# A change to a kernel

A Trainium2 kernel in raw Bass. Each change is traced through the code before it is run; then its result is given, and at the end why.

## The inputs

From the reference program:

~~~python
D_MODEL = 2048
BATCH = 1
SEQ = 256
DEPTH = 1
GLA_HEADS = 4
GLA_KW = D_MODEL // 2
GLA_VW = D_MODEL
GLA_DK = GLA_KW // GLA_HEADS
GLA_DV = GLA_VW // GLA_HEADS
GATE_RANK = 16
GATE_NORM = 16.0
CHUNK = 64
CONV_W = D_MODEL
CONV_K = 3
FFN_HIDDEN = 4 * D_MODEL
EPS = 1e-6
_WIDTHS = (GLA_KW, GLA_KW, GLA_VW, GLA_VW, GATE_RANK, CONV_W, CONV_W, CONV_W, D_MODEL, D_MODEL)
IN_COLS = GLA_KW * 2 + GLA_VW * 2 + GATE_RANK + CONV_W * 3 + D_MODEL * 2
HEAD_DIM = 64
MIX_WIDTH = D_MODEL
N_HEADS_A = (MIX_WIDTH // 2) // HEAD_DIM
N_HEADS_B = (MIX_WIDTH // 2) // HEAD_DIM
WIDTH_A = N_HEADS_A * HEAD_DIM
WIDTH_B = N_HEADS_B * HEAD_DIM
IN_WIDTH = 4 * WIDTH_A + 4 * WIDTH_B
DILATED_CONFIGS = ((128, 1), (512, 4), (2048, 16))
NUM_BUCKETS = 32
T5_MAX_DISTANCE = 1024
GRID_W = 64
NA_ROWS = 8
NA_COLS = 16
NA_COL_BLOCKS = GRID_W // NA_COLS
NA_KEY_COLS = 2 * NA_COLS
DEEPNORM_ALPHA = (2.0 * DEPTH) ** 0.25
DEEPNORM_BETA = (8.0 * DEPTH) ** -0.25
LN_EPS = 1e-5
def setup_inputs(seed=0):
    out = dict(first_inputs(seed))
    for name, value in second_inputs(seed + 1).items():
        if name != "x":
            out[name + "_2"] = value
    return out
def setup_inputs(seed=0):
    import zlib
    import numpy as np
    out = dict(_drawn_inputs(seed))
    spreads = {}
    factors = {'b_gate': 8.0,
     'g_gla_norm': 8.0,
     'g_ffn': 3.442,
     'g_final': 2.777,
     't5_bias_2': 8.0,
     'na_rpb_2': 5.137,
     'ln_bias_2': 2.84}
    for name, (base, spread) in spreads.items():
        noise = np.random.default_rng([zlib.crc32(name.encode()), seed]).standard_normal(out[name].shape)
        drawn = base * np.exp(spread * noise) if base else spread * noise
        out[name] = jnp.asarray(drawn.astype(out[name].dtype))
    for name, factor in factors.items():
        out[name] = (out[name] * factor).astype(out[name].dtype)
    return out
~~~

## The kernel

This version passes the check below. Parts that the changes do not touch are left out, as marked.

~~~python
import numpy as np
import concourse.bass as bass
from concourse import mybir
from contextlib import ExitStack
D = 2048
EPS = 1e-6
LN_EPS = 1e-5
ALPHA = 2.0 ** 0.25
G_MIX, B_GATE, G_GLA, G_FFN, G_FIN = 0, 16, 24, 28, 44
UNITS = ([("q", j) for j in range(2)] + [("k", j) for j in range(2)] + [("v", j) for j in range(4)]
         + [("ga", j) for j in range(4)] + [("r", j) for j in range(4)] + [("ya", j) for j in range(4)]
         + [(n, j) for j in range(4) for n in ("cc", "cx", "cb")]
         + [("gb", j) for j in range(4)] + [("yb", j) for j in range(4)] + [("wo", j) for j in range(4)]
         + [(n, 4 * q + j) for q in range(4) for n in ("up", "down") for j in range(4)]
         + [(n, g) for g in range(4) for n in ("q2", "k2", "v2")]
         + [("y", g) for g in range(4)] + [("out", j) for j in range(4)])
UI = {key: u for u, key in enumerate(UNITS)}
NS = 4 * len(UNITS)
LATER = {"q": ("turn_qk",), "k": ("turn_qk",), "r": ("turn_r",), "cx": ("shift", "none", "conv0", "conv1"), "cb": ("turn_cb",),
         "yb": ("turn_yb",), "wo": ("turn_wo",), "up": ("turn_up",), "q2": ("none", "turn_qk2"),
         "k2": ("turn_qk2",), "y": ("none", "turn_y")}
LEVELS = (128, 64, 32, 16, 8, 4, 2, 1)
# ... lines 23 to 117 left out
def tmp_use(job, a):
    if job == "post" and UNITS[a][0] in ("q", "k", "r", "cc", "cb", "yb", "up", "q2", "k2", "y"):
        return [a]
    if job in ("turn_wo", "turn_x2"):
        return [a]
    return []
SN = {}
TN = {}
def buckets():
    rel = np.arange(511) - 255
    half, exact = 16, 8
    n = np.abs(rel)
    large = exact + (np.log(np.maximum(n, 1) / exact) / np.log(1024 / exact) * (half - exact)).astype(np.int64)
    bucket = (rel > 0) * half + np.where(n < exact, n, np.minimum(large, half - 1))
    first = [0] + [i for i in range(1, 511) if bucket[i] != bucket[i - 1]]
    return [(int(bucket[i]), i, j - i) for i, j in zip(first, first[1:] + [511])]
BUCKETS = buckets()
def number():
    order = []
    tmps = []
    for s in range(NS):
        for job, a in jobs(s):
            order += side_uses(job, a)
            tmps += tmp_use(job, a)
    for n, key in enumerate(order):
        SN[key] = n
    for n, u in enumerate(tmps):
        TN[u] = n
    return tmps
TMPS = number()
def two_block_program(nc, T, C, out):
# ... lines 149 to 151 left out
    ALU = mybir.AluOpType
    ACT = mybir.ActivationFunctionType
    AX = mybir.AxisListType
    ctx = ExitStack()
    with ctx:
        KB = 1024
# ... lines 158 to 164 left out
        def at(name, reg, off, shape, dt=f32):
            return nc.alloc_sbuf_tensor_at(name, shape, dt, offset=region[reg] + off)
        def small(name, shape, dt=f32, bytes_=4):
            n = bytes_
            for s in shape[1:]:
                n *= s
            t = nc.alloc_sbuf_tensor_at(name, shape, dt, offset=misc[0])
            misc[0] += (n + 31) // 32 * 32
            return t
# ... lines 174 to 180 left out
        QK = at("QK", "X", 0, [128, 8, 256])
        SC = at("SC", "X", 8 * KB, [128, 4, 4, 128])
# ... lines 183 to 185 left out
        PT = [at(f"PT{i}", "X", 8 * KB + 2 * KB * i, [128, 2, 256], f32r) for i in range(2)]
# ... lines 187 to 192 left out
        RB = at("RB", "X", 4 * KB, [16, 7, 128])
        t5c = at("t5c", "X", 8 * KB, [16, 32])
        GA = at("GA", "Y", 0, [128, 2, D])
        YT = at("YT", "Y", 0, [128, 16, 256])
        V = at("V", "V", 0, [128, 2, D])
        XT = at("XT", "V", 0, [128, 16, 256])
# ... lines 199 to 201 left out
        GB = at("GB", "V", 0, [128, 2, D])
        qTa = [at(f"qTa{i}", "V", 4 * KB * i, [128, 4, 256], f32r) for i in range(2)]
        kTa = [at(f"kTa{i}", "V", 8 * KB + 4 * KB * i, [128, 4, 256], f32r) for i in range(2)]
        qTl = [at(f"qTl{i}", "A", 8 * KB + 4 * KB * i, [128, 4, 256], f32r) for i in range(2)]
        kTl = [at(f"kTl{i}", "A", 24 * KB + 4 * KB * i, [128, 4, 256], f32r) for i in range(2)]
        qT = at("qT", "B", 0, [128, 8, 256])
        kT = at("kT", "B", 8 * KB, [128, 8, 256])
        cum = at("cum", "B", 16 * KB, [128, 8, 256])
        DD = at("DD", "B", 24 * KB, [128, 8, 256])
        xj = at("xj", "B", 24 * KB, [128, 2, 1024])
        oj = at("oj", "W", 0, [128, 512])
        Vh = at("Vh", "B", 0, [128, 2, D], f32r)
        Vl = at("Vl", "B", 16 * KB, [128, 2, D], f32r)
        SCh = at("SCh", "X", 0, [128, 3, 4, 128], f32r)
        SCl = at("SCl", "W", 2 * KB, [128, 3, 4, 128], f32r)
        gfB = at("gfB", "A", 0, [128, D])
        lngB = at("lngB", "B", 0, [128, D])
        lnbB = at("lnbB", "B", 8 * KB, [128, D])
        vhi = [at(f"vhi{g}", "W", 4 * KB * (g % 2), [128, 2, 512], f32r) for g in range(4)]
        vlo = [at(f"vlo{g}", "A", (16, 20, 16, 24)[g] * KB, [128, 2, 512], f32r) for g in range(4)]
        PTl = [[at(f"PTl{g}{i}", "A", ((0, 0, 0, 8)[g] + 2 * i) * KB, [128, 2, 256], f32r) for i in range(2)]
               for g in range(4)]
        wlr = at("wlr", "W", 0, [128, 16, 16])
        wlr2 = at("wlr2", "W", 1 * KB, [128, 16, 48], f32r)
        ones = at("ones", "W", 4 * KB, [128, 256])
        lrT = at("lrT", "W", 5 * KB, [16, 256])
        lrn = at("lrn", "W", 6 * KB, [128, 2, 16])
        ident = small("ident", [128, 128])
        lvl = small("lvl", [128, 8, 128], u8, 1)
        dmask = small("dmask", [128, 128], u8, 1)
        VT = small("VT", [128, 60])
        rstd = [small(f"rstd{i}", [128, 2]) for i in range(3)]
        ssq = [small(f"ssq{i}", [128, 2, 4]) for i in range(3)]
        sst = [small(f"sst{i}", [128, 2]) for i in range(3)]
        sso = small("sso", [128, 2, 4])
# ... lines 237 to 248 left out
        acc = [[ctx.enter_context(nc.psum_tensor(f"acc{i}{t}", [128, 512], f32)) for t in range(2)] for i in range(2)]
        side = [ctx.enter_context(nc.psum_tensor(f"side{i}", [128, 512], f32)) for i in range(4)]
        t5_d = nc.dram_tensor("t5_scratch", [16, 128, 512], f32).ap()
        rb_d = nc.dram_tensor("rb_scratch", [16, 7, 64, 128], f32).ap()
        xs_d = nc.dram_tensor("x_scratch", [256, D], f32).ap()
        def sem(name):
            return ctx.enter_context(nc.semaphore(name))
# ... lines 256 to 269 left out
        s_read = [sem(f"s_read{i}") for i in range(4)]
        s_xh, s_xl = sem("s_xh"), sem("s_xl")
        s_th = sem("s_th")
        s_zero = sem("s_zero")
        s_lvl, s_one, s_z, s_scz, s_z0 = (sem(n) for n in ("s_lvl", "s_one", "s_z", "s_scz", "s_z0"))
        s_sq = [sem(f"s_sq{i}") for i in range(3)]
        s_ms, s_rt, s_rstd = sem("s_ms"), sem("s_rt"), sem("s_rstd")
        s_lr = sem("s_lr")
        s_st, s_gh, s_gl, s_lh = sem("s_st"), sem("s_gh"), sem("s_gl"), sem("s_lh")
        s_vh1, s_vl1, s_sh, s_sl, s_sc = sem("s_vh1"), sem("s_vl1"), sem("s_sh"), sem("s_sl"), sem("s_sc")
        s_wh, s_wl, s_as, s_g1, s_cum = sem("s_wh"), sem("s_wl"), sem("s_as"), sem("s_g1"), sem("s_cum")
        s_xd, s_er, s_kq, s_dg = sem("s_xd"), sem("s_er"), sem("s_kq"), sem("s_dg")
        s_rv, s_rq, s_ro, s_rx = sem("s_rv"), sem("s_rq"), sem("s_ro"), sem("s_rx")
        s_cw, s_shift, s_cu = sem("s_cw"), sem("s_shift"), sem("s_cu")
        s_yb, s_pq, s_xf = sem("s_yb"), sem("s_pq"), sem("s_xf")
        s_mb, s_nm, s_ex = sem("s_mb"), sem("s_nm"), sem("s_ex")
        s_pn, s_ph, s_pl = sem("s_pn"), sem("s_ph"), sem("s_pl")
        s_vh, s_yh, s_yl = sem("s_vh"), sem("s_yh"), sem("s_yl")
        s_var, s_sd, s_rs, s_nmu = sem("s_var"), sem("s_sd"), sem("s_rs"), sem("s_nmu")
        s_lb, s_oa, s_od, s_op = sem("s_lb"), sem("s_oa"), sem("s_od"), sem("s_op")
        s_dv, s_ac, s_po = sem("s_dv"), sem("s_ac"), sem("s_po")
        def full(*key):
            n = SN[key]
            return s_full[n % 4], n // 4 + 1
        def seen(*key):
            n = SN[key]
            return s_read[n % 4], n // 4 + 1
        def mm_done(u):
            return s_mm, 4 * u + 4
        def evacuated(u):
            return s_ev[u % 2], 2 * (u // 2) + 2
        def split_done(s):
            return 4 * s + 4 if s < 4 else 13 + s
        def arrived(s):
            return s_raw[s % 3], 16 * ((s - 4) // 3 + 1)
        def bias_in(h):
            return s_bia[h % 2], sum(32 if i < 16 else 64 for i in range(h % 2, h + 1, 2))
        def tmp_of(u):
            return tmp[TN[u] % 3]
        def tmp_free(u):
            n = TN[u] - 3
            if n < 0:
                return s_lvl, 1
            kind, j = UNITS[TMPS[n]]
            if kind == "wo":
                return s_sq[1], 2 * j + 2
            if kind == "down":
                return s_sq[2], 2 * (j - 12) + 2
            if kind == "cc":
                return evacuated(TMPS[n] + 2)
            return full("turn", TMPS[n], 1)
        def hi_lo_of(u):
            kind, j = UNITS[u]
            if kind in ("ya", "yb", "up", "q2", "k2", "v2", "y"):
                return B_hi, B_lo
            return A_hi, A_lo
# ... lines 326 to 382 left out
        def asf(ap):
            return ap.bitcast(f32)
# ... lines 385 to 388 left out
        def two(ap):
            return ap.rearrange("p (a b) -> p a b", a=2)
        def sync(e):
            def load_x(g):
                e.dma_start(X0[:, :, 512 * g:512 * g + 512], x_v[:, :, 512 * g:512 * g + 512]).then_inc(s_xin[g], 16)
            def load_xt(i):
                c = slice(i, i + 1) if i < 2 else slice(2 * i - 2, 2 * i)
                e.dma_start(XT[:, c, :], T["lay_xt"][:, c, :]).then_inc(s_xt[i], 16)
            def load_part(s, i):
                n = 4 // len(s_first[s])
                e.dma_start(raw[s % 3][:, n * i:n * i + n, :],
                            weights(s)[:, n * i:n * i + n, :]).then_inc(s_first[s][i], 16)
# ... lines 401 to 561 left out
        def scalar(e):
# ... lines 563 to 565 left out
            def split(s):
                r = s % 3
                e.wait_ge(*arrived(s))
                if s >= 3:
                    e.wait_ge(s_mm, s - 2)
                e.activation(whi[r][:, :, :], raw[r][:, :, :], ACT.Copy).then_inc(s_hi, 1)
            def hi_of(key, dst, b):
                n = SN[key]
                e.wait_ge(*full(*key))
                e.activation(dst[:, 2 * b:2 * b + 2, :], two(side[n % 4][:, :]), ACT.Copy).then_inc(s_th, 1)
            def hi_scaled(key, dst, col, b):
                n = SN[key]
                e.wait_ge(*full(*key))
                for j in range(2):
                    g = VT[:, col + 2 * b + j:col + 2 * b + j + 1]
                    h = e.activation(dst[:, 2 * b + j, :], side[n % 4][:, 256 * j:256 * j + 256], ACT.Copy, scale=g)
                h.then_inc(s_th, 1)
            def fine(s):
                r = s % 3
                if s == 3:
                    e.wait_ge(s_mm, 1)
                for k in range(4):
                    kk = 4 * s + k
                    g = VT[:, G_MIX + kk:G_MIX + kk + 1]
                    e.wait_ge(s_xt[kk if kk < 2 else kk // 2 + 1], 16)
                    e.activation(A_hi[:, kk, :], XT[:, kk, :], ACT.Copy, scale=g).then_inc(s_xh, 1)
                    e.wait_ge(s_first[s][k if s == 0 else k // 2], 16)
                    e.activation(whi[r][:, k, :], raw[r][:, k, :], ACT.Copy).then_inc(s_hi, 1)
            def copies(u, dst, scale):
                for b in range(2):
                    n = SN["turn", u, b]
                    e.wait_ge(*full("turn", u, b))
                    e.activation(dst[:, 2 * b:2 * b + 2, :], two(side[n % 4][:, :]), ACT.Copy,
                                 scale=scale).then_inc(s_read[n % 4], 1)
            def squares(u, i, j):
                tm = tmp_of(u)
                e.wait_ge(*evacuated(u))
                e.wait_ge(*tmp_free(u))
                for t in range(2):
                    e.activation(tm[:, t, :], X1[:, t, 512 * j:512 * j + 512], ACT.Square,
                                 accum_out=ssq[i][:, t, j:j + 1]).then_inc(s_sq[i], 1)
            def root(n):
                e.wait_ge(s_ms, n + 1)
                e.activation(sst[n][:, :], sst[n][:, :], ACT.Sqrt).then_inc(s_rt, 1)
            def post(u):
# ... lines 611 to 615 left out
                if kind in ("q", "k", "cc", "q2", "k2"):
# ... lines 617 to 619 left out
                    if u == UI["k", 1]:
                        e.wait_ge(s_dg, 1)
                    e.activation(tmp_of(u)[:, 0, :], a0[:, :], ACT.Copy, scale=rs[:, 0:1]).then_inc(ev, 1)
                elif kind == "v":
                    e.wait_ge(s_rstd, 1)
                    e.activation(V[:, 0, 512 * j:512 * j + 512], a0[:, :], ACT.Copy, scale=rstd[0][:, 0:1]).then_inc(ev, 1)
                elif kind in ("ga", "gb"):
                    if kind == "gb":
                        e.wait_ge(s_cu, 4)
                    dst = GA if kind == "ga" else GB
                    for t in range(2):
                        e.activation(dst[:, t, 512 * j:512 * j + 512], acc[u % 2][t][:, :], ACT.Sigmoid,
                                     scale=rstd[0][:, t:t + 1]).then_inc(ev, 1)
                elif kind in ("r", "y"):
                    rs = rstd[0] if kind == "r" else rstd[2]
                    e.wait_ge(s_rstd, 1 if kind == "r" else 3)
                    e.wait_ge(*tmp_free(u))
                    if u == UI["r", 0]:
                        e.wait_ge(s_dg, 2)
                    for t in range(2):
                        e.activation(tmp_of(u)[:, t, :], acc[u % 2][t][:, :], ACT.Silu,
                                     scale=rs[:, t:t + 1]).then_inc(ev, 1)
                elif kind == "up":
                    e.wait_ge(s_rstd, 2)
                    e.wait_ge(*tmp_free(u))
                    e.activation(tmp_of(u)[:, 0, :], a0[:, :], ACT.Relu, scale=rstd[1][:, 0:1]).then_inc(ev, 1)
                elif kind == "v2":
                    if j >= 2:
                        e.wait_ge(*full("values", 4 * (j - 2) + 3))
                    e.wait_ge(s_rstd, 3)
                    for t in range(2):
                        e.activation(vhi[j][:, t, :], acc[u % 2][t][:, :], ACT.Copy,
                                     scale=rstd[2][:, t:t + 1]).then_inc(s_vh, 1)
                elif kind == "out" and j == 2:
                    e.activation(lrs[:, :], sst[2][:, :], ACT.Sqrt).then_inc(s_ac, 1)
            e.wait_ge(s_zero, 1)
            e.activation(xj[:, 0, 0:8], tmp[0][:, 0, 0:8], ACT.Copy)
            e.wait_ge(s_vt, 16)
            fine(0)
            fine(1)
            for s in range(NS):
                if s < 2:
                    fine(s + 2)
                elif s + 2 < NS:
                    split(s + 2)
                for job, a in jobs(s):
                    if job == "square":
# ... lines 667 to 674 left out
                    elif job == "lr_split":
                        e.wait_ge(s_c, 48)
                        e.activation(wlr2[:, :, 0:16], wlr[:, :, :], ACT.Copy).then_inc(s_wh, 1)
                        e.wait_ge(s_st, 3)
                        for p in (0, 64):
                            e.activation(wgs[p:p + 16, :], wgu[:, :], ACT.Copy).then_inc(s_gh, 1)
                    elif job == "lr_back":
                        n = SN[job,]
                        e.wait_ge(*full(job))
                        for p in (0, 32):
                            e.activation(lrs3[p:p + 16, :], side[n % 4][0:16, 0:256], ACT.Copy).then_inc(s_lh, 1)
                    elif job == "lr":
                        n = SN[job,]
                        e.wait_ge(*full(job))
                        e.activation(lrT[:, :], side[n % 4][32:48, 0:256], ACT.Copy).then_inc(s_lr, 1)
                    elif job == "lr_turn":
                        n = SN[job,]
                        e.wait_ge(*full(job))
                        e.wait_ge(s_rstd, 1)
                        for t in range(2):
                            c = e.activation(lrn[:, t, :], side[n % 4][:, 16 * t:16 * t + 16], ACT.Copy,
                                             scale=rstd[0][:, t:t + 1])
                        c.then_inc(s_read[n % 4], 1)
                    elif job == "logsig":
                        e.wait_ge(*seen("gate", 3))
# ... lines 700 to 712 left out
                    elif job == "split_v":
                        c = slice(512 * a, 512 * a + 512)
                        e.wait_ge(s_kq, 16)
                        e.wait_ge(*evacuated(UI["v", a]))
                        e.activation(Vh[:, :, c], V[:, :, c], ACT.Copy).then_inc(s_vh1, 1)
                    elif job == "split_sc":
                        for o in (0, 2, 1):
                            if o == 1:
                                e.wait_ge(*seen("turn_sc"))
                            else:
                                e.wait_ge(s_sc, 1)
                            e.activation(SCh[:, o, :, :], SC[:, o, :, :], ACT.Copy).then_inc(s_sh, 1)
                    elif job == "mix":
                        e.wait_ge(*full("mix", a, 1))
                        for t in range(2):
                            n = SN["mix", a, t]
# ... lines 729 to 733 left out
                            e.activation(V[:, t, 512 * a:512 * a + 512], side[n % 4][:, :],
                                         ACT.Copy).then_inc(s_read[n % 4], 1)
                    elif job == "ro":
                        e.wait_ge(s_rv, 1)
# ... lines 738 to 750 left out
                    elif job == "turn_y":
                        j = UNITS[a][1]
                        e.wait_ge(*set_free(a))
                        e.wait_ge(s_xf, 2)
                        e.wait_ge(*full("values", 11 if j < 2 else 15))
                        for b in range(2):
                            k = 4 * j + 2 * b
                            e.wait_ge(*seen("turn", a, b))
                            e.activation(A_hi[:, k:k + 2, :], YT[:, k:k + 2, :], ACT.Copy).then_inc(s_yh, 1)
                    elif job in ("turn_yb", "turn_up"):
                        j = UNITS[a][1] % 4
# ... lines 762 to 772 left out
                            root(i)
                    elif job == "turn_qk2":
                        kind, g = UNITS[a]
                        dst = (qTa if kind == "q2" else kTa)[g % 2]
                        if g >= 2:
                            e.wait_ge(*full("scores", 8 * (g - 2) + 7))
                        else:
                            e.wait_ge(s_xf, 2)
                        for b in range(2):
                            hi_of(("turn", a, b), dst[:, :, :], b)
                    elif job == "att":
                        if a % 2 and a >= 3:
                            p = (a - 3) // 2
                            n = SN["values", p]
                            e.wait_ge(*full("values", p))
                            e.activation(YT[0:64, p, :], side[n % 4][0:64, 0:256], ACT.Copy)
                            e.activation(YT[64:128, p, :], side[n % 4][0:64, 256:512], ACT.Copy).then_inc(s_read[n % 4], 1)
                        for h in ((a - 2, a - 1) if a >= 2 and a % 2 == 0 else ()):
                            n = SN["probs", h]
                            e.wait_ge(*full("probs", h))
                            if h >= 2:
                                e.wait_ge(*full("values", h // 2 - 1))
                            e.activation(PT[h % 2][:, :, :], two(side[n % 4][:, :]), ACT.Copy).then_inc(s_ph, 1)
                        for h in ((a, a + 1) if a < 32 and a % 2 == 0 else ()):
                            b = h % 2
                            e.wait_ge(s_nm, h + 1)
                            for t in range(2):
                                e.activation(Sm[b][:, t, :], Sm[b][:, t, :], ACT.Exp, bias=nmx[b][:, t:t + 1],
                                             accum_out=den[b][:, t:t + 1]).then_inc(s_ex, 1)
                    elif job == "bank_ln":
                        e.wait_ge(s_ln, 32)
                        if a == 0:
                            for b in range(4):
                                last = max(n for n in SN.values() if n % 4 == b)
                                e.wait_ge(s_read[b], last // 4 + 1)
                        else:
                            e.wait_ge(*evacuated(UI["out", 2]))
                        for i in ((0, 1), (2,))[a]:
                            e.activation(gain_at[i], lngB[:, vcols[i]], ACT.Copy).then_inc(s_lb, 1)
                            e.activation(bias_at[i], lnbB[:, vcols[i]], ACT.Copy).then_inc(s_lb, 1)
                    elif job == "post":
                        post(a)
# ... lines 815 to 821 left out
        def vector(e):
# ... lines 823 to 826 left out
            def split(s):
                r = s % 3
                e.wait_ge(s_hi, split_done(s))
                e.tensor_tensor(wlo[r][:, :, :], raw[r][:, :, :], asf(whi[r][:, :, :]), ALU.subtract).then_inc(s_lo, 1)
            def lo_of(key, lo, hi, b):
                nonlocal th
                n = SN[key]
                th += 1
                e.wait_ge(s_th, th)
                e.tensor_tensor(lo[:, 2 * b:2 * b + 2, :], two(side[n % 4][:, :]), asf(hi[:, 2 * b:2 * b + 2, :]),
                                ALU.subtract).then_inc(s_read[n % 4], 1)
            def lo_scaled(key, lo, hi, col, b):
                nonlocal th
                n = SN[key]
                th += 1
                e.wait_ge(s_th, th)
                for j in range(2):
                    g = VT[:, col + 2 * b + j:col + 2 * b + j + 1]
                    d = e.scalar_tensor_tensor(out=lo[:, 2 * b + j, :], in0=side[n % 4][:, 256 * j:256 * j + 256], scalar=g,
                                               in1=asf(hi[:, 2 * b + j, :]), op0=ALU.mult, op1=ALU.subtract)
                d.then_inc(s_read[n % 4], 1)
            def fine(s):
                r = s % 3
                if s == 3:
                    e.wait_ge(s_mm, 1)
                for k in range(4):
                    kk = 4 * s + k
                    g = VT[:, G_MIX + kk:G_MIX + kk + 1]
                    e.wait_ge(s_xh, kk + 1)
                    e.scalar_tensor_tensor(out=A_lo[:, kk, :], in0=XT[:, kk, :], scalar=g, in1=asf(A_hi[:, kk, :]),
                                           op0=ALU.mult, op1=ALU.subtract).then_inc(s_xl, 1)
                    e.wait_ge(s_hi, kk + 1)
                    e.tensor_tensor(wlo[r][:, k, :], raw[r][:, k, :], asf(whi[r][:, k, :]), ALU.subtract).then_inc(s_lo, 1)
            def rms(n):
                nonlocal dv
                e.wait_ge(s_sq[n], 8)
                e.tensor_reduce(sst[n][:, :], ssq[n][:, :, :], AX.X, ALU.add).then_inc(s_dv, 1)
                dv += 1
                e.wait_ge(s_dv, dv)
                e.tensor_scalar(sst[n][:, :], sst[n][:, :], 1.0 / D, EPS, ALU.mult, ALU.add).then_inc(s_ms, 1)
                e.wait_ge(s_rt, n + 1)
                e.reciprocal(rstd[n][:, :], sst[n][:, :]).then_inc(s_rstd, 1)
            def diag(j):
                nonlocal dv
                e.wait_ge(*evacuated(UI["q", j]))
                e.wait_ge(*evacuated(UI["k", j]))
                e.scalar_tensor_tensor(out=xj[:, :, 0:512], in0=tmp_of(UI["q", j])[:, :, :], scalar=0.0625,
                                       in1=tmp_of(UI["k", j])[:, :, :], op0=ALU.mult, op1=ALU.mult).then_inc(s_dv, 1)
                dv += 1
                e.wait_ge(s_dv, dv)
                e.tensor_reduce(dg[:, :, 2 * j:2 * j + 2], xj[:, :, 0:512].rearrange("p t (h d) -> p t h d", h=2),
                                AX.X, ALU.add).then_inc(s_dg, 1)
            def land(m):
                n = SN["gram", m]
                ps = side[n % 4][:, :].rearrange("p (h t) -> p h t", h=4)
                e.wait_ge(*full("gram", m))
                if m == 0:
                    e.tensor_copy(SC[:, 2, :, :], ps).then_inc(s_read[n % 4], 1)
                else:
                    mk = lvl[:, m - 1, :].unsqueeze(1).to_broadcast([128, 4, 128])
                    e.copy_predicated(SC[:, 3, :, :], mk, ps).then_inc(s_read[n % 4], 1)
            def level(m):
# ... lines 889 to 893 left out
                if m > 0:
                    e.wait_ge(*full("gram", m - 1))
                else:
                    for b in range(2):
# ... lines 898 to 910 left out
            def post(u):
# ... lines 912 to 918 left out
                if kind in ("q", "k", "cc", "q2", "k2"):
                    rs = rstd[2] if kind in ("q2", "k2") else rstd[0]
                    e.wait_ge(s_rstd, 3 if kind in ("q2", "k2") else 1)
                    e.wait_ge(*tmp_free(u))
                    e.tensor_scalar(tmp_of(u)[:, 1, :], a1[:, :], rs[:, 1:2], None, ALU.mult).then_inc(ev, 1)
                elif kind == "v":
                    e.tensor_scalar(V[:, 1, cols], a1[:, :], rstd[0][:, 1:2], None, ALU.mult).then_inc(ev, 1)
                elif kind == "r":
                    e.wait_ge(*evacuated(u))
# ... lines 928 to 932 left out
                elif kind == "ya":
                    e.wait_ge(*evacuated(UI["ga", j]))
                    for t in range(2):
                        g = GA[:, t, cols]
                        e.tensor_tensor(g, acc[u % 2][t][:, :], g, ALU.mult).then_inc(ev, 1)
                elif kind == "cx":
                    e.wait_ge(*evacuated(u - 1))
                    for t in range(2):
                        tm = tmp_of(u - 1)[:, t, :]
                        e.scalar_tensor_tensor(out=tm, in0=acc[u % 2][t][:, :], scalar=rstd[0][:, t:t + 1], in1=tm,
                                               op0=ALU.mult, op1=ALU.mult).then_inc(ev, 1)
                elif kind == "cb":
                    e.wait_ge(*tmp_free(u))
                    e.wait_ge(s_cu, j + 1)
                    for t in range(2):
                        e.scalar_tensor_tensor(out=tmp_of(u)[:, t, :], in0=acc[u % 2][t][:, :], scalar=rstd[0][:, t:t + 1],
                                               in1=tmp_of(u - 2)[:, t, :], op0=ALU.mult, op1=ALU.mult).then_inc(ev, 1)
                elif kind == "yb":
                    e.wait_ge(*evacuated(UI["gb", j]))
                    e.wait_ge(*tmp_free(u))
                    for t in range(2):
                        e.tensor_tensor(tmp_of(u)[:, t, :], acc[u % 2][t][:, :], GB[:, t, cols], ALU.mult).then_inc(ev, 1)
                    tm = tmp_of(u)[:, :, :]
                    e.wait_ge(*evacuated(u))
                    e.tensor_tensor(tm, tm, GA[:, :, cols], ALU.add).then_inc(s_yb, 1)
                elif kind in ("wo", "down"):
                    if kind == "wo":
                        e.wait_ge(s_x1, 16)
                    for t in range(2):
                        xv = X1[:, t, 512 * (j % 4):512 * (j % 4) + 512]
                        e.tensor_tensor(xv, acc[u % 2][t][:, :], xv, ALU.add).then_inc(ev, 1)
                elif kind == "up":
                    e.wait_ge(s_rstd, 2)
                    e.wait_ge(*tmp_free(u))
                    e.tensor_scalar(tmp_of(u)[:, 1, :], a1[:, :], rstd[1][:, 1:2], 0.0, ALU.mult, ALU.max).then_inc(ev, 1)
                elif kind == "v2":
                    if j == 3:
                        e.wait_ge(*full("scores", 23))
                    for t in range(2):
                        e.wait_ge(s_vh, 2 * j + t + 1)
                        e.scalar_tensor_tensor(out=vlo[j][:, t, :], in0=acc[u % 2][t][:, :], scalar=rstd[2][:, t:t + 1],
                                               in1=asf(vhi[j][:, t, :]), op0=ALU.mult, op1=ALU.subtract).then_inc(ev, 1)
                elif kind == "out":
                    e.wait_ge(s_x2[j], 16)
                    for t in range(2):
                        xv = X2[:, t, cols]
                        if j == 3:
                            e.wait_ge(s_mm, NS - 2 + t)
                        e.scalar_tensor_tensor(out=xv, in0=xv, scalar=ALPHA, in1=acc[u % 2][t][:, :], op0=ALU.mult,
                                               op1=ALU.add).then_inc(ev, 1)
                        e.wait_ge(ev, 2 * (u // 2) + t + 1)
                        e.bn_stats(bst[:, t, j, :], xv).then_inc(s_dv, 1)
                        dv += 1
                        if j == 3:
                            e.wait_ge(s_dv, dv)
                            e.bn_aggr(mv[:, t, :], bst[:, t, :, :].rearrange("p a b -> p (a b)")).then_inc(s_dv, 1)
                            dv += 1
                            finish(t)
            def divide(h):
                nonlocal dv
                b = h % 2
                e.wait_ge(s_ex, 2 * h + 2)
                e.reciprocal(rd[b][:, :], den[b][:, :]).then_inc(s_dv, 1)
                dv += 1
                e.wait_ge(s_dv, dv)
                for t in range(2):
                    d = e.tensor_scalar(Sm[b][:, t, :], Sm[b][:, t, :], rd[b][:, t:t + 1], None, ALU.mult)
                d.then_inc(s_pn, 1)
            def finish(t):
                v, r, m = lvar[:, t:t + 1], lrs[:, t:t + 1], nmu[:, t:t + 1]
                e.wait_ge(s_dv, dv)
                e.tensor_scalar(v, mv[:, t, 1:2], LN_EPS, None, ALU.add).then_inc(s_var, 1)
                e.wait_ge(s_sd, t + 1)
                e.reciprocal(r, v).then_inc(s_rs, 1)
                e.wait_ge(s_rs, t + 1)
                e.scalar_tensor_tensor(out=m, in0=mv[:, t, 0:1], scalar=-1.0, in1=r, op0=ALU.mult,
                                       op1=ALU.mult).then_inc(s_nmu, 1)
                e.wait_ge(s_lb, 6)
                for i, c in enumerate(vcols):
                    last_stage(X2[:, t, c], gain_at[i], bias_at[i], t, r)
            def last_stage(xv, gn, bi, t, r):
                nonlocal dv
                e.scalar_tensor_tensor(out=xv, in0=xv, scalar=mv[:, t, 0:1], in1=gn, op0=ALU.subtract,
                                       op1=ALU.mult).then_inc(s_dv, 1)
                dv += 1
                e.wait_ge(s_dv, dv)
                e.scalar_tensor_tensor(out=xv, in0=xv, scalar=r, in1=bi, op0=ALU.mult, op1=ALU.add).then_inc(s_od, 1)
            fine(0)
            fine(1)
            for s in range(NS):
# ... lines 1023 to 1030 left out
                for job, a in jobs(s):
                    if job == "rms":
                        rms(a)
                    elif job == "lr_split":
                        e.wait_ge(s_wh, 1)
                        e.tensor_tensor(wlr2[:, :, 32:48], wlr[:, :, :], asf(wlr2[:, :, 0:16]), ALU.subtract).then_inc(s_wl, 1)
                        e.wait_ge(s_gh, 2)
                        e.tensor_tensor(wgs[32:48, :], wgu[:, :], asf(wgs[0:16, :]), ALU.subtract).then_inc(s_gl, 1)
                    elif job == "lr":
                        n = SN[job,]
                        e.wait_ge(s_lr, 1)
                        e.tensor_tensor(lrT[:, :], side[n % 4][0:16, 0:256], lrT[:, :], ALU.add).then_inc(s_read[n % 4], 1)
                    elif job == "lr_back":
                        n = SN[job,]
                        e.wait_ge(s_lh, 2)
                        e.tensor_tensor(lrs3[64:80, :], side[n % 4][0:16, 0:256], asf(lrs3[0:16, :]),
                                        ALU.subtract).then_inc(s_read[n % 4], 1)
                    elif job == "gate":
                        for b in range(4):
                            n = SN["gate", b]
                            e.wait_ge(*full("gate", b))
                            for j in range(2):
                                k = 2 * b + j
                                z = e.tensor_scalar(DD[:, k, :], side[n % 4][:, 256 * j:256 * j + 256],
                                                    VT[:, B_GATE + k:B_GATE + k + 1], None, ALU.add)
                            z.then_inc(s_read[n % 4], 1)
                    elif job == "logsig":
                        e.wait_ge(s_as, 1)
                        e.scalar_tensor_tensor(out=QK[:, :, :], in0=DD[:, :, :], scalar=0.0, in1=QK[:, :, :], op0=ALU.min,
                                               op1=ALU.subtract).then_inc(s_g1, 1)
                    elif job == "scan":
                        e.wait_ge(s_g1, 1)
# ... lines 1063 to 1086 left out
                    elif job == "split_sc":
# ... lines 1088 to 1090 left out
                        e.copy_predicated(SC[:, 0, :, :], upper, SC[:, 3, :, :]).then_inc(s_sc, 1)
                        e.wait_ge(*full("turn_sc"))
                        ps = side[n % 4][:, :].rearrange("p (h t) -> p h t", h=4)
                        e.copy_predicated(SC[:, 1, :, :], upper, ps).then_inc(s_read[n % 4], 1)
                        for i, o in enumerate((0, 2, 1)):
                            e.wait_ge(s_sh, i + 1)
                            e.tensor_tensor(SCl[:, o, :, :], SC[:, o, :, :], asf(SCh[:, o, :, :]), ALU.subtract).then_inc(s_sl, 1)
                    elif job == "ro":
                        e.wait_ge(*seen("mix", 3, 1))
                        e.tensor_scalar(ro[:, :, :], sso[:, :, :], 1.0 / 512, EPS, ALU.mult, ALU.add).then_inc(s_rv, 1)
                        e.wait_ge(s_rq, 1)
                        e.reciprocal(ro[:, :, :], ro[:, :, :]).then_inc(s_ro, 1)
# ... lines 1103 to 1106 left out
                    elif job in ("conv0", "conv1"):
                        j = UNITS[a][1]
                        z = tmp_of(a - 1)
                        def taps(k):
                            return cw[:, k, :].unsqueeze(1).to_broadcast([128, 2, 512])
# ... lines 1112 to 1118 left out
                        else:
                            e.tensor_tensor(z2[:, :, :], z2[:, :, :], taps(0), ALU.mult).then_inc(s_dv, 1)
                            dv += 1
                            e.wait_ge(s_dv, dv)
                            e.tensor_tensor(z1[:, :, :], z1[:, :, :], z2[:, :, :], ALU.add).then_inc(s_dv, 1)
                            dv += 1
                            e.wait_ge(s_dv, dv)
                            e.tensor_tensor(z[:, :, :], z[:, :, :], z1[:, :, :], ALU.add).then_inc(s_cu, 1)
                    elif job == "turn_cb":
                        j = UNITS[a][1]
                        for b in range(2):
                            lo_of(("turn", a, b), B_lo[:, 4 * j:4 * j + 4, :], B_hi[:, 4 * j:4 * j + 4, :], b)
                    elif job == "turn_y":
                        j = UNITS[a][1]
                        e.wait_ge(*seen("values", 4 * j + 3))
                        for b in range(2):
                            n = SN["turn", a, b]
                            k = 4 * j + 2 * b
                            v = YT[:, k:k + 2, :]
                            e.wait_ge(*full("turn", a, b))
                            e.tensor_tensor(v, two(side[n % 4][:, :]), v, ALU.mult).then_inc(s_read[n % 4], 1)
                            e.wait_ge(s_yh, 2 * j + b + 1)
                            e.tensor_tensor(A_lo[:, k:k + 2, :], v, asf(A_hi[:, k:k + 2, :]), ALU.subtract).then_inc(s_yl, 1)
                    elif job in ("turn_yb", "turn_up"):
                        j = UNITS[a][1] % 4
# ... lines 1144 to 1151 left out
                            rms(i)
                    elif job == "spill":
                        e.wait_ge(s_rstd, 3)
                        e.wait_ge(s_gf, 16)
                        for j in range(4):
                            e.wait_ge(*full("turn", UI["down", 12 + j], 1))
                        for t in range(2):
                            e.scalar_tensor_tensor(out=X1[:, t, :], in0=X1[:, t, :], scalar=rstd[2][:, t:t + 1],
                                                   in1=gfB[:, :], op0=ALU.mult, op1=ALU.mult).then_inc(s_xf, 1)
                    elif job == "turn_qk2":
                        kind, g = UNITS[a]
                        hi, lo = ((qTa, qTl) if kind == "q2" else (kTa, kTl))
                        for b in range(2):
                            lo_of(("turn", a, b), lo[g % 2][:, :, :], hi[g % 2][:, :, :], b)
                    elif job == "att":
                        for h in ((a - 2, a - 1) if a >= 2 and a % 2 == 0 else ()):
                            b = h % 2
                            n = SN["probs", h]
                            if h == 0:
                                e.wait_ge(s_xf, 2)
                            e.wait_ge(s_ph, h + 1)
                            e.tensor_tensor(PTl[h // 8][b][:, :, :], two(side[n % 4][:, :]), asf(PT[b][:, :, :]),
                                            ALU.subtract).then_inc(s_read[n % 4], 1)
                        for h in ((a, a + 1) if a < 32 and a % 2 == 0 else ()):
                            b = h % 2
                            n = SN["scores", h]
                            e.wait_ge(*full("scores", h))
                            e.wait_ge(s_mb, h + 1)
                            if h >= 2:
                                e.wait_ge(*full("probs", h - 2))
                            else:
                                e.wait_ge(s_xs, 32)
                            e.scalar_tensor_tensor(out=Sm[b][:, :, :], in0=two(side[n % 4][:, :]), scalar=0.125,
                                                   in1=bia[b][:, :, :], op0=ALU.mult,
                                                   op1=ALU.add).then_inc(s_read[n % 4], 1)
                            e.wait_ge(*seen("scores", h))
                            e.tensor_reduce(mx[b][:, :], Sm[b][:, :, :], AX.X, ALU.max).then_inc(s_dv, 1)
                            dv += 1
# ... lines 1190 to 1193 left out
        def tensor(e):
            def take(key):
                n = SN[key]
                if n >= 4:
                    e.wait_ge(s_read[n % 4], n // 4)
                return side[n % 4], s_full[n % 4]
            def products(s, tiles=(0, 1), ks=range(4)):
# ... lines 1201 to 1220 left out
            def turn(key, b, src):
                bank, done = take(key)
                for j in range(2):
                    for t in range(2):
                        f = e.transpose(bank[:, 256 * j + 128 * t:256 * j + 128 * t + 128], src(t, 2 * b + j), ident[:, :])
                f.then_inc(done, 1)
            def zeros(n):
                for i in range(n):
                    e.matmul(acc[1][0][:, 0:128], tmp[0][:, 0, 0:128], tmp[0][:, 0, 0:128], start=True, stop=True)
            def gram(m):
                w = LEVELS[m]
                e.wait_ge(s_kq, 2 * m + 2)
                bank, done = take(("gram", m))
                for h in range(4):
                    for dd in range(2):
                        row = QK[:, 2 * h + dd, :]
                        f = e.matmul(bank[:, 128 * h:128 * h + 128], row[:, 0:128], row[:, 128:256], start=dd == 0, stop=dd == 1)
                f.then_inc(done, 1)
            def turn_sc():
                e.wait_ge(*seen("gram", 7))
                bank, done = take(("turn_sc",))
                for h in range(4):
                    f = e.transpose(bank[:, 128 * h:128 * h + 128], SC[:, 3, h, :], ident[:, :])
                f.then_inc(done, 1)
            def mix(h):
# ... lines 1246 to 1249 left out
                for t, pairs in ((0, ((0, 0),)), (1, ((2, 0), (1, 1)))):
# ... lines 1251 to 1256 left out
                    f.then_inc(done, 1)
            def scores(h):
                g, j = h // 8, (h % 8) // 2
                if h % 8 == 0:
# ... lines 1261 to 1276 left out
            def probs(h):
                b = h % 2
                e.wait_ge(s_pn, h + 1)
                bank, done = take(("probs", h))
                for s in range(2):
                    for t in range(2):
                        f = e.transpose(bank[:, 256 * s + 128 * t:256 * s + 128 * t + 128],
                                        Sm[b][:, t, 128 * s:128 * s + 128], ident[:, :])
                f.then_inc(done, 1)
            def values(p):
                g, j = p // 4, p % 4
                for h in (2 * p, 2 * p + 1):
                    e.wait_ge(*seen("probs", h))
                if j == 0:
                    e.wait_ge(*evacuated(UI["v2", g]))
                bank, done = take(("values", p))
                for i in range(2):
                    for s in range(2):
                        for n, (x, y) in enumerate(((vlo[g], PT), (vhi[g], PTl[g]), (vhi[g], PT))):
                            f = e.matmul(bank[0:64, 256 * i:256 * i + 256],
                                         x[:, s, 128 * j + 64 * i:128 * j + 64 * i + 64],
                                         y[i][:, s, :], start=s == 0 and n == 0, stop=s == 1 and n == 2)
                f.then_inc(done, 1)
            e.wait_ge(s_zero, 1)
            zeros(11)
            e.wait_ge(s_id, 16)
            for s in range(NS):
                if s < NS - 3:
                    products(s)
                elif s == NS - 1:
                    for t in range(2):
                        for c in range(NS - 3, NS):
                            products(c, (t,))
                for job, a in jobs(s):
                    if job == "lr":
                        e.wait_ge(s_wl, 1)
                        bank, done = take(("lr",))
# ... lines 1314 to 1396 left out
_VECTORS = ["g_mix", "b_gate", "g_gla_norm", "g_ffn", "g_final"]
_INS = ["x", "w_in", "w_gate_up", "w_gla_out", "conv_w", "w_conv_out", "w_o",
        "w_ffn_up", "w_ffn_down", "g_final", "w_in_2", "w_out_2", "na_rpb_2", "ln_gain_2", "ln_bias_2"]
def kernel(**inputs):
# ... lines 1401 to 1408 left out
    for name, a in (("lay_xt", turned), ("lay_vec", _np.concatenate(columns, axis=1)),
# ... lines 1410 to 1412 left out
        T[name] = nc.dram_tensor(name, a.shape, _mybir.dt.from_np(a.dtype), kind="ExternalInput").ap()
    for name in _INS:
        a = _np.ascontiguousarray(inputs[name])
        arrays[f"in_{name}"] = a
        T[name] = nc.dram_tensor(f"in_{name}", a.shape, _mybir.dt.from_np(a.dtype), kind="ExternalInput").ap()
    for name, a in shape_constants().items():
        arrays[f"const_{name}"] = a
        C[name] = nc.dram_tensor(f"const_{name}", a.shape, _mybir.dt.from_np(a.dtype), kind="ExternalInput").ap()
    out = nc.dram_tensor("out", (1, 256, 2048), _mybir.dt.float32, kind="ExternalOutput").ap()
# ... lines 1422 to 1425 left out
~~~

## The check

Each version is built for the chip and then run in the instruction-level simulator with its race detector on. The run must end, and the outputs must be finite and agree with the reference within bounds. A version can fail by a data race, a semaphore race, a deadlock, NaN or inf, wrong values, a read of memory that it has not written, or a refusal by the build. The simulator fills memory that was never written with NaN and refuses most reads of bytes that still belong to an earlier tile. The race detector takes semaphore waits and drains, with what follows from them, as order. Queue order serves between TensorE's matmuls and transposes, except in the row-tile case below; on another engine it does not order a compute instruction's write after an earlier compute instruction's read, whatever the distance. It also counts as data races, when nothing orders them, two engines on one PSUM bank and 32-partition quadrant, reads included; two matmuls from different row tiles of one tiling mode into one bank and quadrant; and two Pool instructions in which different Q7 cores both read or both write the same 16 partitions, the cores being counted from each operand's start partition. A wait on an engine's compute instruction covers its earlier compute instructions. Most reads of SBUF or PSUM bytes last written under another tensor's name are refused, padding included.

## Change 1, to the kernel above

~~~diff
--- before.py
+++ after.py
@@ -217,8 +217,8 @@
         gfB = at("gfB", "A", 0, [128, D])
         lngB = at("lngB", "B", 0, [128, D])
         lnbB = at("lnbB", "B", 8 * KB, [128, D])
-        vhi = [at(f"vhi{g}", "W", 4 * KB * (g % 2), [128, 2, 512], f32r) for g in range(4)]
-        vlo = [at(f"vlo{g}", "A", (16, 20, 16, 24)[g] * KB, [128, 2, 512], f32r) for g in range(4)]
+        vs = [[at(f"vs{g}0", "W", 4 * KB * (g % 2), [128, 8, 128], f32r),
+               at(f"vs{g}1", "A", (16, 20, 16, 24)[g] * KB, [128, 8, 128], f32r)] for g in range(4)]
         PTl = [[at(f"PTl{g}{i}", "A", ((0, 0, 0, 8)[g] + 2 * i) * KB, [128, 2, 256], f32r) for i in range(2)]
                for g in range(4)]
         wlr = at("wlr", "W", 0, [128, 16, 16])
@@ -284,7 +284,7 @@
         s_yb, s_pq, s_xf = sem("s_yb"), sem("s_pq"), sem("s_xf")
         s_mb, s_nm, s_ex = sem("s_mb"), sem("s_nm"), sem("s_ex")
         s_pn, s_ph, s_pl = sem("s_pn"), sem("s_ph"), sem("s_pl")
-        s_vh, s_yh, s_yl = sem("s_vh"), sem("s_yh"), sem("s_yl")
+        s_vh, s_yv, s_yh, s_yl = sem("s_vh"), sem("s_yv"), sem("s_yh"), sem("s_yl")
         s_var, s_sd, s_rs, s_nmu = sem("s_var"), sem("s_sd"), sem("s_rs"), sem("s_nmu")
         s_lb, s_oa, s_od, s_op = sem("s_lb"), sem("s_oa"), sem("s_od"), sem("s_op")
         s_dv, s_ac, s_po = sem("s_dv"), sem("s_ac"), sem("s_po")
@@ -646,9 +646,11 @@
                 elif kind == "v2":
                     if j >= 2:
                         e.wait_ge(*full("values", 4 * (j - 2) + 3))
+                    if j == 3:
+                        e.wait_ge(*full("scores", 23))
                     e.wait_ge(s_rstd, 3)
                     for t in range(2):
-                        e.activation(vhi[j][:, t, :], acc[u % 2][t][:, :], ACT.Copy,
+                        e.activation(vs[j][t][:, :, 0:64], acc[u % 2][t][:, :].rearrange("p (h d) -> p h d", h=8), ACT.Copy,
                                      scale=rstd[2][:, t:t + 1]).then_inc(s_vh, 1)
                 elif kind == "out" and j == 2:
                     e.activation(lrs[:, :], sst[2][:, :], ACT.Sqrt).then_inc(s_ac, 1)
@@ -785,8 +787,8 @@
                             p = (a - 3) // 2
                             n = SN["values", p]
                             e.wait_ge(*full("values", p))
-                            e.activation(YT[0:64, p, :], side[n % 4][0:64, 0:256], ACT.Copy)
-                            e.activation(YT[64:128, p, :], side[n % 4][0:64, 256:512], ACT.Copy).then_inc(s_read[n % 4], 1)
+                            e.activation(YT[0:64, p, :], side[n % 4][64:128, 0:256], ACT.Copy).then_inc(s_yv, 1)
+                            e.activation(YT[64:128, p, :], side[n % 4][0:64, 256:512], ACT.Copy).then_inc(s_yv, 1)
                         for h in ((a - 2, a - 1) if a >= 2 and a % 2 == 0 else ()):
                             n = SN["probs", h]
                             e.wait_ge(*full("probs", h))
@@ -966,12 +968,12 @@
                     e.wait_ge(*tmp_free(u))
                     e.tensor_scalar(tmp_of(u)[:, 1, :], a1[:, :], rstd[1][:, 1:2], 0.0, ALU.mult, ALU.max).then_inc(ev, 1)
                 elif kind == "v2":
-                    if j == 3:
-                        e.wait_ge(*full("scores", 23))
                     for t in range(2):
                         e.wait_ge(s_vh, 2 * j + t + 1)
-                        e.scalar_tensor_tensor(out=vlo[j][:, t, :], in0=acc[u % 2][t][:, :], scalar=rstd[2][:, t:t + 1],
-                                               in1=asf(vhi[j][:, t, :]), op0=ALU.mult, op1=ALU.subtract).then_inc(ev, 1)
+                        e.scalar_tensor_tensor(out=vs[j][t][:, :, 64:128],
+                                               in0=acc[u % 2][t][:, :].rearrange("p (h d) -> p h d", h=8),
+                                               scalar=rstd[2][:, t:t + 1], in1=asf(vs[j][t][:, :, 0:64]), op0=ALU.mult,
+                                               op1=ALU.subtract).then_inc(ev, 1)
                 elif kind == "out":
                     e.wait_ge(s_x2[j], 16)
                     for t in range(2):
@@ -998,6 +1000,13 @@
                 for t in range(2):
                     d = e.tensor_scalar(Sm[b][:, t, :], Sm[b][:, t, :], rd[b][:, t:t + 1], None, ALU.mult)
                 d.then_inc(s_pn, 1)
+            def add_halves(p):
+                n = SN["values", p]
+                for i in range(2):
+                    rows = slice(64 * i, 64 * i + 64)
+                    e.wait_ge(s_yv, 2 * p + i + 1)
+                    c = e.tensor_tensor(YT[rows, p, :], side[n % 4][rows, 256 * i:256 * i + 256], YT[rows, p, :], ALU.add)
+                c.then_inc(s_read[n % 4], 1)
             def finish(t):
                 v, r, m = lvar[:, t:t + 1], lrs[:, t:t + 1], nmu[:, t:t + 1]
                 e.wait_ge(s_dv, dv)
@@ -1164,6 +1173,10 @@
                         for b in range(2):
                             lo_of(("turn", a, b), lo[g % 2][:, :, :], hi[g % 2][:, :, :], b)
                     elif job == "att":
+                        if a % 2 == 0 and a >= 4:
+                            add_halves(a // 2 - 2)
+                        if a == 33:
+                            add_halves(15)
                         for h in ((a - 2, a - 1) if a >= 2 and a % 2 == 0 else ()):
                             b = h % 2
                             n = SN["probs", h]
@@ -1292,10 +1305,9 @@
                 bank, done = take(("values", p))
                 for i in range(2):
                     for s in range(2):
-                        for n, (x, y) in enumerate(((vlo[g], PT), (vhi[g], PTl[g]), (vhi[g], PT))):
-                            f = e.matmul(bank[0:64, 256 * i:256 * i + 256],
-                                         x[:, s, 128 * j + 64 * i:128 * j + 64 * i + 64],
-                                         y[i][:, s, :], start=s == 0 and n == 0, stop=s == 1 and n == 2)
+                        for n, y in enumerate((PTl[g], PT)):
+                            f = e.matmul(bank[:, 256 * i:256 * i + 256], vs[g][s][:, 2 * j + i, :], y[i][:, s, :],
+                                         start=s == 0 and n == 0, stop=s == 1 and n == 1)
                 f.then_inc(done, 1)
             e.wait_ge(s_zero, 1)
             zeros(11)
~~~

### Trace

1. Hunks in diff order.
- H1: `vhi`/`vlo` become `vs[g][0]` (W, 4 KB·(g%2)) and `vs[g][1]` (A, 16/20/16/24 KB), each [128, 8, 128] f32r. The split is now by token tile; columns 0:64 hold hi, 64:128 lo.
- H2: new semaphore `s_yv`.
- H3: ScalarE `v2` post gains `full("scores", 23)` for j == 3 and writes `vs[j][t][:, :, 0:64]`.
- H4: ScalarE values copies read `side[64:128, 0:256]` and `side[0:64, 256:512]`, and increment `s_yv` in place of `s_read`.
- H5: VectorE `v2` post loses the scores wait and writes `vs[j][t][:, :, 64:128]`.
- H6: new `add_halves(p)` on VectorE reads the side bank, updates `YT`, increments `s_read`.
- H7: calls at even a ≥ 4 with p = a//2 − 2, and at a == 33 with p = 15.
- H8: `values` issues four matmuls per half i onto all 128 partitions.

2. Space. 8·128·4 = 4096 bytes = 2·512·4, at the old offsets, so nothing grows. One semaphore is added.

3. Values. Accumulator column 64·h + d maps to head h = 2j + i; the old slice began at 128j + 64i = 64(2j+i), the same columns. `vs[g][s][:, 2*j+i, :]` is [128, 128], so output rows 0:64 are vhi·(PTl+PT) and rows 64:128 are vlo·(PTl+PT). For i = 0 ScalarE copies rows 64:128 (lo) into `YT[0:64]` and VectorE adds rows 0:64 (hi). For i = 1 ScalarE copies rows 0:64 (hi) into `YT[64:128]` and VectorE adds rows 64:128 (lo). The sum is the old three terms plus the small vlo·PTl.

4. Accumulation flags. The i = 0 group (start at s=0, n=0; stop at s=1, n=1) is issued whole before the i = 1 start. The Trainium skill, "PSUM — Partial Sum Buffer", states that a first matmul clears written-bits over the bank, not data, and that matmuls complete in program order. Columns 0:256 are final when i = 1 clears the bits.

5. Operand legality. `add_halves` has one PSUM input and one SBUF input; both inputs and the output start at partition 0 or 64. The ScalarE copy from partitions 64:128 to 0:64 starts on quadrant boundaries; the Trainium skill does not say whether a 64-partition shift downward is accepted, so this stays a small open build risk. In the `v2` post the SBUF input `asf(vs[j][t][:, :, 0:64])` and the scalar both start at partition 0. All bytes of `vs[j][t]` are written under that name before `values`: `evacuated(UI["v2", g])` counts the two VectorE `ev` increments, each behind `s_vh ≥ 2j+t+1`.

6. Aliasing of `vs`. ScalarE now writes region A too. For j = 2, A16 and W0 were last read by `values` 0..3, and `full("values", 3)` precedes the write. For j = 3, A24 is `kTl[0]`, read by scores of g = 2 (h 16..23); the moved wait covers it, and VectorE inherits it through `s_vh`. W4 is covered by `full("values", 7)`. For j = 0, 1 ScalarE writes A16/A20 after `s_rstd ≥ 3` and its accumulator wait; VectorE now writes W after `s_vh`. Earlier users of those bytes are fixed by lines left out (post, products, set_free).

7. Do ScalarE and VectorE meet on one bank × quadrant? With `s_yv` counting: p = 0 gives 1, 2; p = 7 gives 15, 16; p = 15 gives 31, 32. In `add_halves(p)`:
- i = 0 waits `s_yv ≥ 2p+1`, then reads partitions 0:64, columns 0:256 (quadrants 0, 1).
- i = 1 waits `s_yv ≥ 2p+2`, then reads partitions 64:128.
ScalarE's first copy reads quadrants 2, 3 and gives 2p+1. Its second copy reads `side[n % 4][0:64, 256:512]`, quadrants 0, 1 of the same bank, and gives 2p+2. VectorE's i = 0 add waits only for the first copy. It reads the same bank and the same quadrants as the second copy; the columns differ, but the same PSUM page states that two engines collide on a bank × quadrant even at disjoint columns, reads included. The i = 0 wait alone does not order the pair; an earlier wait might.

8. Earlier VectorE waits, p = 0..14. ScalarE copies p at a = 2p+3; `add_halves(p)` runs first in VectorE's job a = 2p+4. A wait that names the second copy itself or a ScalarE compute instruction issued after it would cover it. In the printed VectorE `att` code the `s_ph` waits sit at even a: at a = 2p+2 it waits `s_ph` for PT copies made in ScalarE's a = 2p+2, earlier than the copies. The `s_ph` waits of a = 2p+4 come after `add_halves`. `divide(h)` waits `s_ex ≥ 2h+2`: the exps of h = 2p+2, 2p+3 are issued at a = 2p+2, before the copies; those of a = 2p+4 wait `s_nm`, which follows the max that VectorE computes later in job 2p+4, after `add_halves`. So no `divide` before `add_halves(p)` covers it. With p = 0: copies at a = 3, add at a = 4 after `s_yv ≥ 1`.

9. Other covering waits. Between steps VectorE's `split` waits `s_hi ≥ split_done(s)`, a ScalarE instruction. ScalarE issues `split(s+2)` at the top of step s, ahead of that step's jobs. VectorE's loop head (lines 1023–1030) and `jobs` are left out, so which `split` precedes job a = 2p+4, and whether a = 2p+3 and 2p+4 fall in different steps, is not printed. If VectorE's step s+1 opens with a wait on ScalarE's `split(s+3)`, and the two jobs lie in steps s and s+1, that wait covers both copies. The lag between copy (odd a) and add (next even a) fits such an order but does not prove it.

10. The last pair, p = 15. ScalarE copies at a = 33 ((33−3)//2 = 15). VectorE calls `add_halves(15)` at a == 33, the same job, hence the same step. A `split` wait at the head of that step names a ScalarE instruction issued before the copies. The waits of a = 32 (`s_ph ≥ 31, 32`) name PT copies issued at ScalarE's a = 32, also earlier. Nothing printed precedes `add_halves(15)` in a = 33, so its i = 0 read is ordered only by `s_yv ≥ 31`, while the second copy gives 32. Only another job of that step, placed before `att` on VectorE, could help, and jobs share one order on both engines, so such a job waits on earlier ScalarE work. The pair is unordered.

11. Bank release and deadlock. `s_read` of a values bank still gets one increment, now from the i = 1 add, which follows `s_yv ≥ 2p+2` and covers the i = 0 add. It arrives a step later; `take` needs it four side uses on, and `side_uses` is left out. `add_halves(p)` depends only on `full("values", p)` through ScalarE and stands first in its job, so no cycle appears in printed lines. `turn_y` on VectorE waits `seen("values", 4j+3)`, now its own increment; a placement before that `add_halves` would hang, and `jobs` decides it.

12. Weighing. Values, flags, space and aliasing close. The read-read conflict between ScalarE's second copy and VectorE's i = 0 add is unordered for p = 15 on every schedule and possibly for each earlier p. A hang or build refusal is only possible. The forecast is a data race on the side PSUM bank, quadrants 0 and 1.

Verdict before the run: it fails with a data race (chance of passing: 10 in 100).

### Result

The version failed with a data race.

~~~text
PsumBankConflict: PSUM bank conflict (core 0): DVE READ(side1) and the earlier Activation READ(side1) both use PSUM bank 5, partitions 0-31, and nothing orders them: the earlier instruction is Activation instruction #795 and engine DVE is only synchronized with Activation instructions through #794.
Prior Instruction I-3503 : ACT Activation out=[dt.float32@YT_85_set+265984:[[4096, 64], [1, 256]]] in=[dt.float32@side1_set+256:[[512, 64], [1, 256]], 0, 1, 0] func=ActivationFunctionType.Copy  update:S[s_yv]++1
Current Instruction I-5698 : DVE TensorTensor wait:S[s_yv]>=31 out=[dt.float32@YT_85_set+3840:[[4096, 64], [1, 256]]] in=[dt.float32@side1_set:[[512, 64], [1, 256]], dt.float32@YT_85_set+3840:[[4096, 64], [1, 256]]] op=AluOpType.add 
~~~

## Trying a fix

Step 10 found this: DVE I-5698, the i = 0 add of p = 15, waits only `s_yv` >= 31, while Activation #795 (I-3503), the second copy, still reads side1, bank 5. Both adds must wait for 2p+2; the shared helper mends every p.

~~~diff
--- before.py
+++ after.py
@@ -1003,7 +1003,7 @@
             def add_halves(p):
                 n = SN["values", p]
+                e.wait_ge(s_yv, 2 * p + 2)
                 for i in range(2):
                     rows = slice(64 * i, 64 * i + 64)
-                    e.wait_ge(s_yv, 2 * p + i + 1)
                     c = e.tensor_tensor(YT[rows, p, :], side[n % 4][rows, 256 * i:256 * i + 256], YT[rows, p, :], ALU.add)
                 c.then_inc(s_read[n % 4], 1)
~~~

One wait for 2p+2 now stands before both adds, so both ScalarE reads of the bank are over before VectorE touches it. The count is reachable, since the copies need only `full("values", p)`: no new cycle. The final total of 32 matches p = 15. What remains is a fault hidden behind the first, in `turn_y` or in the numbers; `turn_y` 3 already had to follow the copies at a = 33, so a hang is unlikely. Chance of passing: 90 in 100.

The patched version passed the check.

The pass confirms that waiting for 2p+2 clears the report and that no hang or wrong value lay behind it; the patched version was not run on a chip. It cures the fault, and gives up only an overlap that was itself the collision. The forecast's "the copies need only `full("values", p)`" is too narrow: ScalarE's queue order also puts its earlier waits, such as `s_nm`, before them. Its view of `turn_y` leaned on the left-out `jobs`.

## Why change 1 failed

The rule comes from the Trainium skill, "PSUM — Partial Sum Buffer": two engines may not access one bank × 32-partition quadrant at once, reads and disjoint columns included. It gives error status 1004 and wrong read data on trn2, so a run on the chip would meet this fault whenever the two reads overlap. Before the change ScalarE alone read a values bank and released it through `s_read`.

The trace in hindsight. Step 10 decided it, building on steps 7 and 8. Steps 6, 9 and 11 rested on left-out lines (`jobs`, `products`, `side_uses`, VectorE's loop head), as did step 10's claim that no other job of that step covers the second copy. Step 11 was also inexact in two places: `add_halves(p)` also follows the earlier waits in the queues of ScalarE and VectorE, and for p = 15 the release comes in the same job as the copies, not a step later. The first report comes at the last pair, so the earlier pairs were likely ordered by some other wait, perhaps the `split` wait of step 9. The patched version keeps the copy from partitions 64:128 and the later bank release, so the build doubt of step 5 and the hang doubt of step 11 are settled for build and simulator.

To carry over. When a change gives a PSUM bank a second reading engine, list bank and quadrant for every access and check that each of the other engine's accesses to that quadrant is ordered before or after it, not only the one whose data is needed. Test the last trip apart when it is called from a different place than the others.
